# Two-layer transformer: forgetting, dilated and memory attention, gated FFN, RMS norms

A Trainium2 kernel in Tile, and a series of changes to it. Each change is traced through the code, then its result is given.

`trunk` runs `attention_phase` and `ffn_phase` for two layers, with activations held feature-major in two 512-column halves. Weights are streamed by `load_w`, which splits each into a float32r `hi` and a residual `lo`, and `mm3g` sums three PE products into one PSUM bank. ScalarE and VectorE evacuate banks and, with GpSimd, build the splits, the norms and the softmax. Inside `attention_phase`, `tc.manual_schedule(engines={mybir.EngineType.PE})` keeps PE in written order, and generators interleave norms and projections with attention. Tile orders all other work through data dependencies and through the slots of each tag, such as three `whi`, three `wlo`, four `wraw` and two `"p"` banks.

## The inputs

The reference program's inputs, by name, type and shape:

~~~text
x: float32 [1, 1024, 1024]
mem: float32 [1, 256, 1024]
norm_mix: float32 [2, 1024]
norm_mem: float32 [2, 1024]
norm_ffn: float32 [2, 1024]
w_in_fox: float32 [1, 1024, 2572]
b_forget: float32 [1, 12]
w_in_dil: float32 [1, 1024, 2560]
w_mem_kv: float32 [2, 1024, 512]
w_out: float32 [2, 1024, 1024]
w_up: float32 [2, 1024, 5632]
conv_w: float32 [2, 3, 5632]
conv_b: float32 [2, 5632]
w_down: float32 [2, 2816, 1024]
norm_final: float32 [1024]
~~~

## The kernel

This version passes the check below.

~~~python
import itertools
import concourse.bass as bass
from concourse import mybir
from concourse._compat import with_exitstack
F32 = mybir.dt.float32
R32 = mybir.dt.float32r
BF16 = mybir.dt.bfloat16
AF = mybir.ActivationFunctionType
ALU = mybir.AluOpType
AX = mybir.AxisListType
P = 128
T = 1024
KD = 8
NT = T // P
HT = 512
MT = 256
NMIX = 12
NPAIR = NMIX // 2
FFC = 22
GROUPS = [4, 4, 4, 4, 2, 4]
EPS = 1e-6
WC = 512
BIG = 3.0e38
@with_exitstack
def trunk(ctx, tc, a, out):
    nc = tc.nc
    sb = ctx.enter_context(tc.tile_pool(name="sb", bufs=1))
    pp = ctx.enter_context(tc.tile_pool(name="ps", bufs=1, space=bass.MemoryType.PSUM))
    dram = ctx.enter_context(tc.tile_pool(name="dram", bufs=1, space=bass.MemoryType.DRAM))
    def big(name, dt=R32):
        return sb.tile([P, 8, 2 * P], dt, tag="v", name=name, bufs=3)
    def qk(name, dt=R32):
        return sb.tile([P, T], dt, tag="qk", name=name, bufs=10)
    def ptt(name, shape, dt=R32):
        return sb.tile(shape, dt, tag="pt", name=name, bufs=6)
    def yt(name):
        return sb.tile([P, T], F32, tag="P", name=name, bufs=3)
    def tab(name):
        return sb.tile([P, T], F32, tag="tab", name=name, bufs=3)
    def sqt(name, dt=F32):
        return sb.tile([P, HT], dt, tag="sq", name=name, bufs=5)
    def small(name, w=4, tag="m", bufs=8):
        return sb.tile([P, w], F32, tag=tag, name=name, bufs=bufs)
    NB = {"s": 3, "p": 2, "tp": 2, "o": 1}
    def bank(tag, name="bk"):
        return pp.tile([P, HT], F32, tag=tag, name=name, bufs=NB[tag])
    def psp():
        return bank("p")
    rot = {}
    def bank_of(key, tags):
        rot[key] = rot.get(key, -1) + 1
        return bank(tags[rot[key] % len(tags)])
    ident = sb.tile([P, P], F32, name="ident")
    ones = sb.tile([P, P], F32, name="ones")
    identb = sb.tile([P, P], BF16, name="identb")
    trim = sb.tile([P, P], BF16, name="trim")
    gains = sb.tile([P, 7, KD], F32, name="gains")
    mhalf = sb.tile([P, 4], F32, name="mhalf")
    zero = sb.tile([P, MT], BF16, name="zero")
    nc.vector.memset(ones, 1.0)
    nc.vector.memset(mhalf, -0.5)
    nc.vector.memset(zero, 0.0)
    warm = small("warm")
    nc.scalar.activation(warm, mhalf, AF.Square)
    nc.scalar.dma_start(gains, a["gains"])
    nc.scalar.dma_start(ident, a["c_ident"])
    nc.scalar.dma_start(identb, a["c_identb"])
    nc.scalar.dma_start(trim, a["c_trim"])
    o_scr = [[dram.tile([P, T], F32, name=f"oscr{l}_{c}") for c in range(KD)] for l in range(2)]
    h_scr = [[dram.tile([P, HT], F32, name=f"hscr{c}_{h}") for h in range(2)] for c in range(KD)]
    c_scr = dram.tile([NMIX, T], F32, name="cscr")
    def move(dst, src):
        nc.sync.dma_start(dst.bitcast(F32) if dst.dtype == R32 else dst,
                          src.bitcast(F32) if src.dtype == R32 else src)
    def load_w(src, cols=1024):
        hi = sb.tile([P, 1024], R32, tag="whi", name="whi", bufs=3)
        lo = sb.tile([P, 1024], R32, tag="wlo", name="wlo", bufs=3)
        if len(src.shape) == 3:
            src = src.rearrange("p k n -> p (k n)")
        for c0 in range(0, cols, WC):
            w = slice(c0, min(cols, c0 + WC))
            n = w.stop - w.start
            raw = sb.tile([P, WC], F32, tag="wraw", name="wraw", bufs=4)
            nc.sync.dma_start(raw[:, :n], src[:, w])
            nc.scalar.copy(hi[:, w], raw[:, :n])
            nc.gpsimd.tensor_tensor(lo[:, w], raw[:, :n], hi[:, w].bitcast(F32), op=ALU.subtract)
        return hi, lo
    def x_tiles(half):
        return (sb.tile([P, KD, HT], R32, tag=f"xh{half}", name=f"xh{half}"),
                sb.tile([P, KD, HT], R32, tag=f"xl{half}", name=f"xl{half}"))
    def norm_rb(acc, psum, n=4):
        return list(norm_stages(acc, psum, n))[-1]
    def norm_stages(acc, psum, n=4):
        st = psum()
        for t in range(n):
            nc.tensor.matmul(st[:, t:t + 1], lhsT=acc[:, t * P:(t + 1) * P], rhs=ones[:, 0:1], start=True, stop=True)
        ms = small("nms")
        nc.vector.tensor_scalar(ms[:, :n], st[:, :n], 1.0 / T, EPS, op0=ALU.mult, op1=ALU.add)
        rs = small("nrs")
        nc.gpsimd.tensor_tensor(rs[:, :n], ms[:, :n], mhalf[:, :n], op=ALU.pow)
        dg = sqt("dg").rearrange("p (n q) -> p n q", n=4)
        nc.vector.tensor_tensor(dg[:, :n, :], ident.unsqueeze(1).to_broadcast([P, n, P]),
                                rs[:, :n].unsqueeze(2).to_broadcast([P, n, P]), op=ALU.mult)
        yield None
        rb = psum()
        nc.tensor.matmul(rb[:, :n * P], lhsT=ones, rhs=dg[:, :n, :], start=True, stop=True)
        yield rb
    def square_acc(acc, h, first, sq=None):
        w = h.shape[-1]
        if first:
            nc.scalar.activation(acc[:, :w], h, AF.Square)
            return
        sq = (sq or sqt)("sq")
        nc.scalar.activation(sq[:, :w], h, AF.Square)
        nc.vector.tensor_tensor(acc[:, :w], acc[:, :w], sq[:, :w], op=ALU.add)
    def norm_split(h_k, rb, gi, hi, lo):
        for k in range(KD):
            w = h_k(k).shape[-1]
            xn = sqt("xn")
            nc.vector.scalar_tensor_tensor(xn[:, :w], h_k(k), gains[:, gi, k:k + 1], rb[:, :w],
                                           op0=ALU.mult, op1=ALU.mult)
            nc.scalar.copy(hi(k), xn[:, :w])
            eng = nc.gpsimd if k % 2 else nc.vector
            eng.tensor_tensor(lo(k), xn[:, :w], hi(k).bitcast(F32), op=ALU.subtract)
    def mm3g(ps, whi, wlo, xhi, xlo, nk, cost=0, first=True, last=True):
        for k in range(nk):
            nc.tensor.matmul(ps, lhsT=whi(k), rhs=xhi(k), start=(first and k == 0), stop=False)
            nc.tensor.matmul(ps, lhsT=whi(k), rhs=xlo(k), start=False, stop=False)
            nc.tensor.matmul(ps, lhsT=wlo(k), rhs=xhi(k), start=False, stop=(last and k == nk - 1))
            yield 3 * cost
    def run(g):
        for _ in g:
            pass
    def mm3(*args):
        run(mm3g(*args))
    def cols(w, n=P):
        return lambda k: w[:, k * n:(k + 1) * n]
    def put_v(dst, ps):
        s = ps.rearrange("p (h d) -> p h d", h=2)
        f = dst.rearrange("p h (s d) -> p (h s) d", s=2)
        dh = f[:, 0::3, :]
        nc.scalar.copy(dh, s)
        nc.vector.tensor_tensor(f[:, 1:3, :], s, dh.bitcast(F32), op=ALU.subtract)
    def mem_norm(l):
        mh = [qk(f"mh{i}").rearrange("p (k t) -> p k t", k=4) for i in range(2)]
        ml = [qk(f"ml{i}").rearrange("p (k t) -> p k t", k=4) for i in range(2)]
        macc = sqt("macc")
        mT = [tab(f"mT{i}").rearrange("p (k t) -> p k t", k=4) for i in range(2)]
        for i in range(2):
            nc.sync.dma_start(mT[i], a["memT"][:, 4 * i:4 * i + 4, :])
        for k in range(KD):
            square_acc(macc, mT[k // 4][:, k % 4, :], k == 0)
        rb = norm_rb(macc, psp, 2)
        mhk, mlk = (lambda k: mh[k // 4][:, k % 4, :]), (lambda k: ml[k // 4][:, k % 4, :])
        norm_split(lambda k: mT[k // 4][:, k % 4, :], rb, 3 * l + 1, mhk, mlk)
        return mhk, mlk
    def mem_kv(l, mhk, mlk, kms, vm):
        for c in range(2):
            hi, lo = load_w(a["wkm"][l, c])
            ps = psp()
            mm3(ps[:, :MT], cols(hi), cols(lo), mhk, mlk, KD)
            t = sqt("kmn", R32).rearrange("p (x t) -> p x t", x=2)
            nc.scalar.copy(t[:, 0, :], ps[:, :MT])
            nc.vector.tensor_tensor(t[:, 1, :], ps[:, :MT], t[:, 0, :].bitcast(F32), op=ALU.subtract)
            for half in range(2):
                src = t[half * 64:half * 64 + 64, :, :]
                move(kms[c][0:64, :, half, :], src)
                move(kms[c][64:128, :, half, :], src)
            yield
        ps = [bank("s") for _ in range(2)]
        for i in range(2):
            hi, lo = load_w(a["wvm"][l, i])
            for t in range(2):
                ts_ = slice(t * P, (t + 1) * P)
                mm3(ps[t][:, :256], lambda k: mhk(4 * i + k)[:, ts_], lambda k: mlk(4 * i + k)[:, ts_],
                    cols(hi, 256), cols(lo, 256), 4, 0, i == 0, i == 1)
            yield
        for t in range(2):
            for pr in range(2):
                put_v(vm[:, t, 2 * pr:2 * pr + 2, :], ps[t][:, pr * P:(pr + 1) * P])
    X = [None, None]
    MEM = {}
    NEXT = []
    O = {}
    H = {}
    PART = {}
    KORD = list(range(NPAIR - 2)) + [NPAIR, NPAIR + 1, NPAIR - 2, NPAIR - 1]
    def h_tiles(half):
        if half == 0:
            t = [big("h0", F32).rearrange("p a b -> p (a b)").rearrange("p (n t) -> p n t", n=4) for _ in range(2)]
            H[0] = lambda n: t[n // 4][:, n % 4, :]
        else:
            t = big("h1", F32).rearrange("p a b -> p (a b)").rearrange("p (n t) -> p n t", n=4)
            u = [yt("h1").rearrange("p (n t) -> p n t", n=2) for _ in range(2)]
            H[1] = lambda n: t[:, n, :] if n < 4 else u[n // 2 - 2][:, n % 2, :]
    def load_h(l, n, half, dst=None):
        nc.sync.dma_start((dst or H[half])(n), a["xT"][:, n, half * HT:half * HT + HT] if l == 0 else h_scr[n][half])
    def load_o(l, half):
        if (l, half) in O:
            return O[l, half]
        oh, ol = O[l, half] = x_tiles(half)
        for c in KORD[:-1]:
            raw = sqt("oraw")
            nc.sync.dma_start(raw, o_scr[l][c][:, half * HT:half * HT + HT])
            nc.scalar.copy(oh[:, c, :], raw)
            nc.gpsimd.tensor_tensor(ol[:, c, :], raw, oh[:, c, :].bitcast(F32), op=ALU.subtract)
        return oh, ol
    def residual(ps, n, half, src=None):
        nc.vector.tensor_tensor(H[half](n), (src or H[half])(n), ps, op=ALU.add)
    def x_split(half, rb, gi):
        X[half] = x_tiles(half)
        xh, xl = X[half]
        norm_split(H[half], rb, gi, lambda k: xh[:, k, :], lambda k: xl[:, k, :])
    def out_final(l, half, acc, psum):
        oh, ol = O[l, half]
        c = NPAIR - 1
        hi, lo = load_w(a["wol"][l])
        for n in range(KD):
            ps = psum(n)
            mm3(ps, lambda k: cols(hi)(n), lambda k: cols(lo)(n), lambda k: oh[:, c, :], lambda k: ol[:, c, :], 1)
            residual(ps, n, half, PART[l] if half else None)
            square_acc(acc, H[half](n), n == 0)
            yield n
    def attention_phase(l):
        with tc.manual_schedule(engines={mybir.EngineType.PE}):
            if l == 0:
                z = small("z", NT * NMIX, "z", 1).rearrange("p (t h) -> p t h", t=NT)
                bfb = small("bfb", NMIX, "bfb", 1)
                nc.scalar.dma_start(bfb, a["bf"])
            vts = {}
            def proj_v(g):
                wf = (l == 0 and g == 0)
                n = 268 if wf else 256
                kb = 3 if wf else 4
                hl, tiles = [], []
                def half_of(half):
                    if half == 0:
                        if wf:
                            hl.extend(load_w(a["wvf"][:, 3 * i:min(3 * i + 3, KD), :], cols=n * min(3, KD - 3 * i))
                                      for i in range(3))
                        else:
                            hl.extend(load_w(a[f"wv{l}"][g, i]) for i in range(2))
                        tiles.extend(big("vt").rearrange("p t (h d) -> p t h d", h=2) for _ in range(2))
                        vts[2 * g], vts[2 * g + 1] = tiles
                    xh, xl = X[half]
                    for tt in range(4):
                        t = 4 * half + tt
                        ts_ = slice(tt * P, tt * P + P)
                        ps = psp()
                        yield from mm3g(ps[:, :n], lambda k: xh[:, k, ts_], lambda k: xl[:, k, ts_],
                                        lambda k: hl[k // kb][0][:, (k % kb) * n:(k % kb) * n + n],
                                        lambda k: hl[k // kb][1][:, (k % kb) * n:(k % kb) * n + n], KD, 113)
                        if wf:
                            nc.vector.tensor_tensor(z[:, t, :], ps[:, 256:268], bfb, op=ALU.add)
                        for pr in range(2):
                            put_v(tiles[pr][:, t, :, :], ps[:, pr * P:(pr + 1) * P])
                return half_of(0), half_of(1)
            def proj_fm(hl, half, rope):
                hi, lo = hl
                hs = slice(half * HT, half * HT + HT)
                xh, xl = X[half]
                ps = psp()
                yield from mm3g(ps, cols(hi), cols(lo), lambda k: xh[:, k, :], lambda k: xl[:, k, :], KD, 216)
                if not rope:
                    return ps, nc.vector
                q, qs = sqt("ropeq"), sqt("ropeqs")
                for b in range(4):
                    nc.scalar.copy(qs[32 * b:32 * b + 32, :], ps[32 * (b ^ 1):32 * (b ^ 1) + 32, :])
                nc.vector.tensor_tensor(q, ps, ropec[:, hs], op=ALU.mult)
                nc.gpsimd.tensor_tensor(qs, qs, ropes[:, hs], op=ALU.mult)
                nc.vector.tensor_tensor(q, q, qs, op=ALU.add)
                return q, nc.gpsimd
            def proj_q(wi, half, dst, rope):
                if half == 0:
                    dst["w" + str(wi)] = load_w(a[f"wq{l}"][wi])
                    dst["q"] = qk("qa"), qk("qb")
                src, eng = yield from proj_fm(dst["w" + str(wi)], half, rope)
                hs = slice(half * HT, half * HT + HT)
                for i, t in enumerate(dst["q"]):
                    r, o = slice(64 * i, 64 * i + 64), slice(64 - 64 * i, 128 - 64 * i)
                    nc.scalar.copy(t[r, hs], src[r, :])
                    eng.tensor_tensor(t[o, hs], src[r, :], t[r, hs].bitcast(F32), op=ALU.subtract)
            def proj_k(wi, half, dst, rope):
                if half == 0:
                    dst["w" + str(wi)] = load_w(a[f"wq{l}"][wi])
                    dst["k"], dst["kl"] = (qk("ka"), qk("kb")), qk("kl")
                src, eng = yield from proj_fm(dst["w" + str(wi)], half, rope)
                hs = slice(half * HT, half * HT + HT)
                for i, t in enumerate(dst["k"]):
                    r, o = slice(64 * i, 64 * i + 64), slice(64 - 64 * i, 128 - 64 * i)
                    nc.scalar.copy(t[r, hs], src[r, :])
                    move(t[o, hs], t[r, hs])
                    eng.tensor_tensor(dst["kl"][r, hs], src[r, :], t[r, hs].bitcast(F32), op=ALU.subtract)
            ops = {p: {} for p in range(NPAIR)}
            def proj_qk(p, half):
                yield from proj_q(2 + 2 * p, half, ops[p], l == 1)
                yield from proj_k(3 + 2 * p, half, ops[p], l == 1)
            def scores(y, m, qst, q2, kst, k2, i, nk, bias, tri):
                qs = slice(i * P, (i + 1) * P)
                npc = (nk + HT - 1) // HT
                for pc in range(npc):
                    c0, c1 = pc * HT, min(nk, pc * HT + HT)
                    s = bank("s")
                    mask = tri and pc == npc - 1
                    sw = s[:, :c1 - c0]
                    nc.tensor.matmul(sw, lhsT=qst[:, qs], rhs=kst[:, c0:c1], start=True, stop=False)
                    nc.tensor.matmul(sw, lhsT=q2[:, qs], rhs=k2[:, c0:c1], start=False, stop=not mask)
                    if mask:
                        nc.tensor.matmul(s[:, c1 - c0 - P:c1 - c0], lhsT=identb, rhs=trim, start=False, stop=True)
                    nc.vector.tensor_tensor_reduce(
                        out=y[:, c0:c1], in0=sw, in1=bias(c0, c1), scale=-0.125,
                        scalar=BIG if pc == 0 else m[:, pc - 1:pc],
                        op0=ALU.add, op1=ALU.min, accum_out=m[:, pc:pc + 1])
                nc.scalar.activation(y[:, :nk], y[:, :nk], AF.Exp, bias=m[:, npc - 1:npc], scale=-1.0,
                                     accum_out=m[:, 2:3])
                nc.vector.reciprocal(m[:, 3:4], m[:, 2:3])
                nc.vector.tensor_scalar(y[:, :nk], y[:, :nk], m[:, 3:4], None, op0=ALU.mult)
            def transpose_p(y, j0, nj, ph, pl):
                tp = bank("tp").rearrange("p (j q) -> p j q", j=4)
                for jj in range(nj):
                    j = j0 + jj
                    nc.tensor.transpose(tp[:, jj, :], y[:, j * P:(j + 1) * P], ident)
                nc.scalar.copy(ph, tp[:, :nj, :])
                nc.vector.tensor_tensor(pl, tp[:, :nj, :], ph.bitcast(F32), op=ALU.subtract)
            def fold(o, odd, c, half):
                rows = slice(64, 128) if odd else slice(0, 64)
                other = slice(0, 64) if odd else slice(64, 128)
                t = sqt("fold")
                nc.scalar.copy(t[rows, :], o[other, :])
                nc.vector.tensor_tensor(t[rows, :], o[rows, :], t[rows, :], op=ALU.add)
                if c == NPAIR - 1:
                    oh, ol = load_o(l, half)
                    nc.scalar.copy(oh[rows, c, :], t[rows, :])
                    nc.vector.tensor_tensor(ol[rows, c, :], t[rows, :], oh[rows, c, :].bitcast(F32), op=ALU.subtract)
                    return
                nc.sync.dma_start(o_scr[l][c][rows, half * HT:half * HT + HT], t[rows, :])
            def new_m():
                return small("m")
            def mem_attn(qms, kms, vm, fill):
                ys, pts = {}, {}
                seq = [(c, hh, i) for c in range(2) for hh in range(2) for i in range(NT // 2)]
                D = 1
                for s in range(len(seq) + D + 1):
                    if s < len(seq):
                        c, hh, i = seq[s]
                        y, m = sqt("ym").rearrange("p (x t) -> p x t", x=2), small("mm", 8, "mm", 3)
                        ps = bank("s").rearrange("p (x t) -> p x t", x=2)
                        for x in range(2):
                            q = qms[c][hh][:, i * MT + x * P:i * MT + x * P + P]
                            for r in range(2):
                                nc.tensor.matmul(ps[:, x, :], lhsT=q, rhs=kms[c][:, r, hh, :], start=(r == 0), stop=(r == 1))
                        nc.vector.tensor_reduce(m[:, 0:2], ps, axis=AX.X, op=ALU.max)
                        nc.vector.tensor_scalar(m[:, 2:4], m[:, 0:2], -0.125, None, op0=ALU.mult)
                        for x in range(2):
                            nc.scalar.activation(y[:, x, :], ps[:, x, :], AF.Exp, bias=m[:, 2 + x:3 + x], scale=0.125,
                                                 accum_out=m[:, 4 + x:5 + x])
                        nc.vector.reciprocal(m[:, 6:8], m[:, 4:6])
                        nc.vector.tensor_tensor(y, y, m[:, 6:8].unsqueeze(2).to_broadcast([P, 2, MT]), op=ALU.mult)
                        ys[s] = y
                    fill.at(s - len(seq) - D - 1)
                    fill.go(.6)
                    b = s - D - 1
                    if b >= 0:
                        c, hh, i = seq[b]
                        if i % 2 == 0:
                            o = bank("o")
                        q0 = (i % 2) * MT
                        pt = pts.pop(b)
                        for j in range(2):
                            for r in range(2):
                                nc.tensor.matmul(o[:, q0:q0 + MT], lhsT=vm[:, j, 2 * c + hh, :],
                                                 rhs=pt[:, r, :, j, :], start=(j == 0 and r == 0), stop=(j == 1 and r == 1))
                        if i % 2 == 1:
                            fold(o, hh == 1, NPAIR + c, i // 2)
                    fill.go(.1)
                    b = s - D
                    if 0 <= b < len(seq):
                        y = ys.pop(b)
                        tp = bank("tp").rearrange("p (x j q) -> p x j q", x=2, j=2)
                        for x in range(2):
                            for j in range(2):
                                nc.tensor.transpose(tp[:, x, j, :], y[:, x, j * P:(j + 1) * P], ident)
                        pt = pts[b] = ptt("ptm", [P, 2, 2, 2, P])
                        nc.scalar.copy(pt[:, 0], tp)
                        nc.vector.tensor_tensor(pt[:, 1], tp, pt[:, 0].bitcast(F32), op=ALU.subtract)
                    fill.go(.3)
            def out_part(half):
                oh, ol = load_o(l, half)
                if half == 0:
                    h_tiles(0)
                    dst = H[0]
                else:
                    hp = [qk("hp", F32).rearrange("p (n t) -> p n t", n=2) for _ in range(4)]
                    dst = PART[l] = lambda n: hp[n // 2][:, n % 2, :]
                for n in range(KD):
                    load_h(l, n, half, dst)
                for n in range(KD):
                    hi, lo = load_w(a["wo"][l, n])
                    ps = psp()
                    yield from mm3g(ps, lambda k: cols(hi)(KORD[k]), lambda k: cols(lo)(KORD[k]),
                                    lambda k: oh[:, KORD[k], :], lambda k: ol[:, KORD[k], :], KD - 1, 216)
                    nc.vector.tensor_tensor(dst(n), dst(n), ps, op=ALU.add)
            def out_last():
                acc = sqt("acc")
                for n in out_final(l, 0, acc, lambda n: psp()):
                    yield 648
                g = norm_stages(acc, psp)
                while True:
                    yield None
                    rb = next(g)
                    if rb is not None:
                        break
                x_split(0, rb, 3 * l + 2)
            def forget():
                cu = yt("cu")
                nc.scalar.dma_start(cu, a["c_cum"])
                w = NT * NMIX
                zf = z.rearrange("p t h -> p (t h)")
                e = [sqt(f"fz{i}")[:, :w] for i in range(4)]
                nc.vector.scalar_tensor_tensor(e[0], zf, -1.0, zf, op0=ALU.mult, op1=ALU.max)
                nc.scalar.activation(e[0], e[0], AF.Exp, scale=-1.0)
                nc.vector.tensor_scalar(e[1], e[0], 1.0, None, op0=ALU.add)
                nc.vector.tensor_scalar(e[2], e[1], -1.0, None, op0=ALU.add)
                nc.vector.tensor_tensor(e[0], e[0], e[2], op=ALU.subtract)
                nc.vector.reciprocal(e[2], e[1])
                nc.vector.tensor_tensor(e[0], e[0], e[2], op=ALU.mult)
                nc.scalar.activation(e[1], e[1], AF.Ln)
                nc.vector.tensor_tensor(e[0], e[0], e[1], op=ALU.add)
                lf = e[3]
                nc.vector.scalar_tensor_tensor(lf, zf, 0.0, e[0], op0=ALU.min, op1=ALU.subtract)
                yield None
                crow = yt("crow")
                for half in range(2):
                    ps = psp()
                    nt = 4 * half + 4
                    for t in range(nt):
                        c0 = max(t * P - half * HT, 0)
                        g0 = half * HT + c0 - t * P
                        nc.tensor.matmul(ps[:NMIX, c0:HT], lhsT=lf[:, t * NMIX:(t + 1) * NMIX],
                                         rhs=cu[:, g0:g0 + HT - c0], start=(t == 0), stop=(t == nt - 1))
                    nc.scalar.copy(crow[:NMIX, half * HT:half * HT + HT], ps[:NMIX, :])
                nc.sync.dma_start(c_scr, crow[:NMIX, :])
            class Fill:
                def __init__(self):
                    self.q, self.now, self.credit, self.rate = [], 0, 0.0, 0.0
                def add(self, gen, cst, dl, early=-1000, name=None):
                    self.q.append([gen, cst, dl, early, name])
                def at(self, now):
                    self.now, cum, self.rate = now, 0.0, 0.0
                    for it in self.q:
                        if it[3] > now:
                            break
                        cum += it[1]
                        self.rate = max(self.rate, cum / max(it[2] - now, 0.5))
                    self.credit = min(self.credit, 0.0)
                def go(self, frac):
                    self.credit += self.rate * frac
                    while self.credit > 0 and self.q and self.q[0][3] <= self.now:
                        self.step()
                def step(self):
                    cst = next(self.q[0][0], None)
                    if cst is None:
                        self.q.pop(0)
                    else:
                        self.credit -= cst
                        self.q[0][1] -= cst
                def need(self, name):
                    while any(it[4] == name for it in self.q):
                        self.step()
                def drain(self):
                    while self.q:
                        self.step()
            def x_load(half):
                hs = slice(half * HT, half * HT + HT)
                xs = []
                for k in range(0, KD, 2):
                    t = yt("xT") if half and k < 4 else ptt("xT", [P, T], F32)
                    t = t.rearrange("p (k t) -> p k t", k=2)
                    xs.append(t)
                    for kk in range(2):
                        nc.sync.dma_start(t[:, kk, :], a["xT"][:, k + kk, hs])
                return xs
            def x_norm(half, xs):
                acc = sqt("xacc")
                for k in range(KD):
                    square_acc(acc, xs[k // 2][:, k % 2, :], k == 0,
                               lambda name: sb.tile([P, HT], F32, tag="v", name=name, bufs=3))
                yield
                for rb in norm_stages(acc, psp):
                    yield
                X[half] = x_tiles(half)
                xh, xl = X[half]
                norm_split(lambda k: xs[k // 2][:, k % 2, :], rb, 0, lambda k: xh[:, k, :], lambda k: xl[:, k, :])
            none = iter(())
            xn = [none, none]
            if l == 0:
                MEM[0] = mem_norm(0)
                xn[0] = x_norm(0, x_load(0))
                next(xn[0])
            vk = big("vk").rearrange("p a b -> p (a b)")
            kms = [k.rearrange("p (x h t) -> p x h t", x=2, h=2) for k in (vk[:, T:], qk("km"))]
            vm = vk[:, :T].rearrange("p (t h d) -> p t h d", t=2, h=4)
            nx = NEXT[0] if l else none
            for i, _ in enumerate(mem_kv(l, *MEM[l], kms, vm)):
                if i:
                    next(xn[0], None)
                next(nx, None)
            run(nx)
            qmd = [{}, {}]
            for half in range(2):
                if l == 0 and half == 0:
                    xn[1] = x_norm(1, x_load(1))
                    next(xn[1])
                for c in range(2):
                    run(proj_q(c, half, qmd[c], False))
                    next(xn[1], None)
                run(xn[1])
            qms = [d["q"] for d in qmd]
            if l == 1:
                ropec, ropes, toep = tab("ropec"), tab("ropes"), tab("toep")
                nc.sync.dma_start(ropec, a["c_ropec"])
                nc.sync.dma_start(ropes, a["c_ropes"])
                nc.sync.dma_start(toep, a["c_toep"])
            fill = Fill()
            QK, V, OP = 48 * 216, 96 * 113, 168 * 216
            v0 = proj_v(0)
            if l == 0:
                f = forget()
                fill.add(v0[0], V, 0)
                fill.add(v0[1], V, 0)
                fill.add(f, 0, 0)
                fill.add(proj_qk(0, 0), QK, 0)
                fill.add(f, 0, 0)
                fill.add(proj_qk(0, 1), QK, 0)
            else:
                fill.add(proj_qk(0, 0), QK, 0)
                fill.add(proj_qk(0, 1), QK, 0)
                fill.add(v0[0], V, 0)
                fill.add(v0[1], V, 6, name=("vb", 0))
            mem_attn(qms, kms, vm, fill)
            while len(fill.q) > l:
                fill.step()
            for p in range(1, NPAIR):
                g = p // 2
                v = proj_v(g) if p % 2 == 0 else None
                fill.add(proj_qk(p, 0), QK, 16 * p - (1.5, 2.5)[l], 16 * p - 16, ("a", p))
                fill.add(proj_qk(p, 1), QK, 16 * p + (2.5, 1.5)[l], 16 * p - 16, ("b", p))
                if v:
                    fill.add(v[0], V, 16 * p + 2, 16 * p - 13, ("va", p))
                    fill.add(v[1], V, 16 * p + 6, 16 * p - 13, ("vb", p))
            fill.add(out_part(0), OP, 94, 83, "o0")
            fill.add(out_part(1), OP, 104, 84, "o1")
            seq = [(p, hh, i) for p in range(NPAIR) for hh in range(2) for i in range(NT)]
            st = {}
            D = 2
            def emit_s(s):
                p, hh, i = seq[s]
                qst, kst, kl = ops[p]["q"], ops[p]["k"], ops[p]["kl"]
                if i == 0 and l == 0:
                    cb = tab("cb")
                    nc.sync.dma_start(cb, c_scr[2 * p + hh:2 * p + hh + 1, :].to_broadcast([P, T]))
                    st["cb"] = cb
                if l == 0:
                    cb = st["cb"]
                    bias = lambda c0, c1: cb[:, c0:c1]
                else:
                    bias = lambda c0, c1: toep[:, (7 - i) * P + c0:(7 - i) * P + c1]
                y, m = yt("y"), new_m()
                rows = slice(64 * hh, 64 * hh + 64)
                scores(y, m, qst[hh], qst[hh][rows, :], kst[hh], kl[rows, :], i, (i + 1) * P, bias, l == 0)
                st["y", s] = y
            def emit_t(s):
                p, hh, i = seq[s]
                y = st.pop(("y", s))
                iw = slice((i % 2) * P, (i % 2 + 1) * P)
                for jb in range(i // 4 + 1):
                    key = ("pt", s // 2, jb)
                    if key not in st:
                        st[key] = (ptt("pth", [P, 4, MT]), ptt("ptl", [P, 4, MT]))
                    ph, pl = st[key]
                    nj = min(4, i + 1 - 4 * jb)
                    transpose_p(y, 4 * jb, nj, ph[:, :nj, iw], pl[:, :nj, iw])
            def emit_pv(s):
                p, hh, i = seq[s]
                qq = i // 2
                if qq % 2 == 0:
                    st["o"] = bank("o")
                o = st["o"]
                q0 = (qq % 2) * MT
                for j in range(i + 1):
                    off = P if j == i else 0
                    for x in range(2):
                        nc.tensor.matmul(o[:, q0 + off:q0 + MT], lhsT=vts[p][:, j, hh, :],
                                         rhs=st["pt", s // 2, j // 4][x][:, j % 4, off:MT],
                                         start=(j == 0 and x == 0), stop=(j == i and x == 1))
                if qq % 2 == 1:
                    fold(o, hh == 1, p, qq // 2)
            last = out_last()
            LAST = len(seq) - 5 + D + 1
            for s in range(len(seq) + D + 1):
                if s < len(seq):
                    p, i = s // 16, s % 16
                    if i in (0, 4):
                        fill.need(("ab"[i // 4], p))
                    fill.at(s)
                    emit_s(s)
                else:
                    fill.at(s)
                b = s - D - 1
                if b % 2 == 1:
                    fill.go(.6)
                    if b >= 0:
                        if b % 16 in (1, 5):
                            fill.need(("v" + "ab"[b % 16 // 4], b // 16))
                        emit_pv(b)
                    if s == LAST:
                        fill.need("o0")
                        while next(last, None) is not None:
                            fill.step()
                    fill.go(.1)
                else:
                    fill.go(.5)
                if 0 <= s - D < len(seq):
                    emit_t(s - D)
                if s in (LAST + 2, LAST + 3):
                    next(last, None)
                fill.go(0.30 if b % 2 == 1 else 0.50)
            fill.drain()
    def ffn_phase(l):
        UP = ["s", "tp", "s", "tp", "s"]
        DN = ["p", "p", "o"]
        ALL = ["p", "p", "o", "s", "tp", "s", "tp", "s"]
        cw = small("cw", 2 * FFC * 4, "cw", 1).rearrange("p (c j) -> p c j", j=4)
        nc.sync.dma_start(cw, a["cw"][:, l])
        def norm_later(half, acc, gi):
            for rb in norm_stages(acc, psp):
                yield
            x_split(half, rb, gi)
        def normed(half, acc, gi):
            x_split(half, norm_rb(acc, psp), gi)
        h_tiles(1)
        acc = sqt("acc")
        run(out_final(l, 1, acc, lambda n: bank_of("all", ALL)))
        normed(1, acc, 3 * l + 2)
        up_st = {}
        def up_half(ci, half):
            if half == 0:
                t = tab("gate") if ci % 2 else qk("val", F32)
                up_st[ci] = load_w(a["wu"][l, ci]) + (t, small("edge", 2, "edge", 4))
            hi, lo, t, e = up_st[ci]
            w = lambda i: cw[:, ci, i:i + 1]
            ps = bank_of("up", UP)
            xh, xl = X[half]
            mm3(ps, cols(hi), cols(lo), lambda k: xh[:, k, :], lambda k: xl[:, k, :], KD)
            o = half * HT
            nc.scalar.activation(t[:, o:o + HT], ps, AF.Identity, bias=w(3), scale=w(2))
            for d in (1, 2):
                nc.vector.scalar_tensor_tensor(t[:, o + d:o + HT], ps[:, :HT - d], w(2 - d), t[:, o + d:o + HT],
                                               op0=ALU.mult, op1=ALU.add)
            if half == 0:
                nc.vector.tensor_copy(e, ps[:, HT - 2:])
            else:
                for d in (1, 2):
                    nc.vector.scalar_tensor_tensor(t[:, o:o + d], e[:, 2 - d:], w(2 - d), t[:, o:o + d],
                                                   op0=ALU.mult, op1=ALU.add)
        def gate(j):
            v, g = up_st.pop(2 * j)[2], up_st.pop(2 * j + 1)[2]
            nc.scalar.activation(g, g, AF.Silu)
            nc.gpsimd.tensor_tensor(v, v, g, op=ALU.mult)
            gh = qk("gh")
            gl = ptt("gl", [P, T])
            nc.scalar.copy(gh, v)
            nc.vector.tensor_tensor(gl, v, gh.bitcast(F32), op=ALU.subtract)
            return gh, gl
        def up(j):
            todo = [(2 * j + s, half) for s in range(2) for half in range(2)]
            if j == 0:
                todo = [(0, 0), (1, 0), (2, 0), (0, 1), (1, 1)]
            elif j == 1:
                todo = [(2, 1), (3, 0), (3, 1)]
            for ci, half in todo:
                up_half(ci, half)
            return gate(j)
        base = [sum(GROUPS[:i]) for i in range(len(GROUPS))]
        def down(gi, gt, last):
            G = GROUPS[gi]
            nb = 8 // G
            ws = {}
            def w_of(n, half):
                b = n // nb
                if (b, half) not in ws:
                    ws[b, half] = load_w(a["wd"][l, base[gi] + b])
                hi, lo = ws[b, half]
                o0 = (n % nb) * G
                return (lambda k: cols(hi)(o0 + k)), (lambda k: cols(lo)(o0 + k))
            def one(n, half):
                hs = slice(half * HT, half * HT + HT)
                ps = bank_of("all", ALL) if last else bank_of("dn", DN)
                whi, wlo = w_of(n, half if last else 0)
                mm3(ps, whi, wlo, lambda k: gt[k][0][:, hs], lambda k: gt[k][1][:, hs], G)
                residual(ps, n, half)
            if not last:
                for n in range(KD):
                    for half in range(2):
                        one(n, half)
                return
            for half in range(2):
                hs = slice(half * HT, half * HT + HT)
                acc = sqt("acc")
                for n in range(KD):
                    one(n, half)
                    square_acc(acc, H[half](n), n == 0)
                    if l == 0:
                        nc.sync.dma_start(h_scr[n][half], H[half](n))
                if l == 0:
                    if half == 0:
                        normed(half, acc, 3)
                    else:
                        NEXT.append(norm_later(1, acc, 3))
                    continue
                rb = norm_rb(acc, psp)
                for k in range(KD):
                    nc.vector.scalar_tensor_tensor(H[half](k), H[half](k), gains[:, 6, k:k + 1], rb,
                                                   op0=ALU.mult, op1=ALU.mult)
                    nc.sync.dma_start(out[:, k, hs], H[half](k))
        gts, j = [], 0
        for gi, G in enumerate(GROUPS):
            gts.append([])
            for x in range(G):
                gts[gi].append(up(j))
                j += 1
                if gi and x == (G - 1 if gi == len(GROUPS) - 1 else 0):
                    down(gi - 1, gts[gi - 1], False)
        if l == 0:
            MEM[1] = mem_norm(1)
        down(len(GROUPS) - 1, gts[-1], True)
    for l in range(2):
        attention_phase(l)
        ffn_phase(l)
def _layouts(i):
    import ml_dtypes
    import numpy as np
    f = {k: np.asarray(v) for k, v in i.items()}
    c = lambda v: np.ascontiguousarray(v)
    def fm(w, n):
        return w.reshape(KD, P, n, P).transpose(2, 1, 0, 3).reshape(n, P, KD * P)
    def nat(w):
        n = w.shape[1]
        return w.reshape(2, 4, P, n).transpose(0, 2, 1, 3).reshape(2, P, 4 * n)
    r = {}
    r["xT"] = c(f["x"][0].T.reshape(KD, P, T).transpose(1, 0, 2))
    r["memT"] = c(f["mem"][0].T.reshape(KD, P, MT).transpose(1, 0, 2))
    for l, w in ((0, f["w_in_fox"][0]), (1, f["w_in_dil"][0])):
        q, k, v, qm = w[:, 0:768], w[:, 768:1536], w[:, 1536:2304], w[:, -256:]
        qc, kc, mc = fm(q, 6), fm(k, 6), fm(qm, 2)
        r[f"wq{l}"] = c(np.concatenate([mc] + [x[p:p + 1] for p in range(6) for x in (qc, kc)], 0))
        r[f"wv{l}"] = c(np.stack([nat(v[:, g * 256:(g + 1) * 256]) for g in range(3)], 0))
        if l == 0:
            wvf = np.concatenate([v[:, :256], w[:, 2304:2316]], 1)
            r["wvf"] = c(wvf.reshape(KD, P, 268).transpose(1, 0, 2))
    r["bf"] = c(np.broadcast_to(f["b_forget"][0][None, :], (P, NMIX)))
    kv = f["w_mem_kv"]
    r["wkm"] = c(np.stack([fm(kv[l][:, :256], 2) for l in range(2)], 0))
    r["wvm"] = c(np.stack([nat(kv[l][:, 256:]) for l in range(2)], 0))
    r["wo"] = c(np.stack([fm(f["w_out"][l], 8) for l in range(2)], 0))
    lp = NPAIR - 1
    r["wol"] = c(f["w_out"][:, lp * P:(lp + 1) * P, :])
    wu = np.stack([fm(f["w_up"][l], 2 * FFC) for l in range(2)], 0)
    r["wu"] = c(wu.reshape(2, 2, FFC, P, KD * P).transpose(0, 2, 1, 3, 4).reshape(2, 2 * FFC, P, KD * P))
    wd = []
    for l in range(2):
        w, base, row = f["w_down"][l], 0, []
        for G in GROUPS:
            nb = 8 // G
            blk = w[base * P:(base + G) * P].reshape(G, P, 8 // nb, nb, P).transpose(2, 1, 3, 0, 4)
            row.append(blk.reshape(8 // nb, P, KD * P))
            base += G
        wd.append(np.concatenate(row, 0))
    r["wd"] = c(np.stack(wd, 0))
    cwb = np.concatenate([f["conv_w"], f["conv_b"][:, None, :]], 1)
    r["cw"] = c(cwb.reshape(2, 4, 2, FFC, P).transpose(4, 0, 3, 2, 1).reshape(P, 2, 2 * FFC, 4))
    gs = [f["norm_mix"][0], f["norm_mem"][0], f["norm_ffn"][0], f["norm_mix"][1], f["norm_mem"][1], f["norm_ffn"][1],
          f["norm_final"]]
    r["gains"] = c(np.stack(gs, 0).reshape(7, KD, P).transpose(2, 0, 1))
    r["c_ident"] = np.eye(P, dtype=np.float32)
    r["c_identb"] = np.eye(P).astype(ml_dtypes.bfloat16)
    qi, ki = np.arange(P)[:, None], np.arange(P)[None, :]
    r["c_trim"] = np.where(ki > qi, -1e30, 0.0).astype(ml_dtypes.bfloat16)
    r["c_cum"] = np.where(np.arange(T)[None, :] >= qi, -8.0, 0.0).astype(np.float32)
    inv = (np.float32(1.0) / np.power(np.float32(10000.0), np.arange(0, 64, 2, dtype=np.float32) / np.float32(64)))
    ang = np.arange(T, dtype=np.float32)[:, None] * inv.astype(np.float32)[None, :]
    cs, sn = np.cos(ang).astype(np.float32).T, np.sin(ang).astype(np.float32).T
    r["c_ropec"] = c(np.concatenate([cs] * 4, 0))
    r["c_ropes"] = c(np.concatenate([-sn, sn, -sn, sn], 0))
    d = ((7 - np.arange(8))[None, :, None] * P + qi[:, :, None] - np.arange(P)[None, None, :]).reshape(P, T)
    n = np.zeros(d.shape)
    for win, dil in ((128, 1), (512, 4), (2048, 16)):
        n += (d >= 0) & (d % dil == 0) & (d <= win)
    r["c_toep"] = np.where(n > 0, 8.0 * np.log(np.maximum(n, 1)), -1e30).astype(np.float32)
    return r
def kernel(**inputs):
    import numpy as np
    import concourse.bacc as bacc
    import concourse.tile as tile
    from concourse.bass_utils import run_bass_kernel_spmd
    nc = bacc.Bacc("TRN2", target_bir_lowering=False, num_devices=1, dynamic_dma_scratch_size=1024)
    arrays, args = {}, {}
    for name, v in _layouts(inputs).items():
        arrays[f"in_{name}"] = v
        args[name] = nc.dram_tensor(f"in_{name}", v.shape, mybir.dt.from_np(v.dtype), kind="ExternalInput").ap()
    out = nc.dram_tensor("out_0", (P, KD, T), F32, kind="ExternalOutput").ap()
    with tile.TileContext(nc) as tc:
        trunk(tc, args, out)
    r = run_bass_kernel_spmd(nc, [arrays], core_ids=[0])
    got = r.results[0]["out_0"]
    return np.ascontiguousarray(got.transpose(1, 0, 2).reshape(T, T).T)[None]
~~~

## The check

Each version is built for the chip and then run in the instruction-level simulator with its race detector on. The run must end, and the outputs must be finite and agree with the reference within bounds. A version can fail by a data race (a PSUM bank conflict among them), a semaphore race, a deadlock, NaN or inf, wrong values, a read of memory that it has not written, or a refusal by the build. The simulator fills memory that was never written with NaN and refuses most reads of bytes that still belong to an earlier tile. Tile gives a tile its slot at its first write; tiles of one tag take their slots in the order in which the code first writes them, while other ready work may be reordered; a deadlock over slots is found when the kernel is built.

## Change 1, to the kernel above

~~~diff
--- before.py
+++ after.py
@@ -167,7 +167,7 @@
                 move(kms[c][0:64, :, half, :], src)
                 move(kms[c][64:128, :, half, :], src)
             yield
-        ps = [bank("s") for _ in range(2)]
+        ps = [psp() for _ in range(2)]
         for i in range(2):
             hi, lo = load_w(a["wvm"][l, i])
             for t in range(2):
~~~

The two value-projection accumulators that `mem_kv` holds across its `wvm` loop now come from tag `"p"`, through `psp()`, instead of tag `"s"`. Two things are to be checked: whether `rb` in `norm_stages`, stepped through `xn[0]` at the yield between the two passes, can get a `"p"` bank, and whether the layer-1 steps of `NEXT[0]` free their `"p"` banks before both `ps` tiles need them.

`NB` gives tag `"p"` two banks. In layer 0, after the two of `mem_norm`, its tiles are first written in this order: the two key `ps`, `st`, `ps[0]`, `ps[1]`, `rb`. The key banks are emptied into `kmn` and `st` by the `ms` read, so the first `wvm` pass puts `ps[0]` and `ps[1]` in the two slots. The yield after that pass resumes `xn[0]`, and the matmul into `rb` wants a third bank.

Both `ps` banks are held until `put_v`, which follows the second pass. `manual_schedule` keeps PE in written order, so the second pass's matmuls stand behind `rb`'s matmul. `rb` waits for `put_v`, `put_v` for the second pass, and the second pass for `rb`. The circle is closed.

In layer 1 `NEXT[0]` steps from the first yield, so `rb` is written before the `wvm` passes. `ps[1]` waits for its bank, whose readers are `norm_split`'s VectorE instructions, which need no later matmul. That place holds; the build deadlocks on layer 0.

Verdict: it deadlocks.

Result: the version deadlocked.

~~~text
DeadlockException: Deadlock detected!
Tile sq_457 (needed by I-458, InstActivation from kernel.py::114) is waiting for a slot of tag 'v' of pool 'sb' (bufs=3); all of that tag's slots are held by sq_451, sq_454, vk_226.
Tile bk_359 (needed by I-360, InstMatmult from kernel.py::106) is waiting for a slot of tag 'p' of pool 'ps' (bufs=2); all of that tag's slots are held by bk_323, bk_324.
Tile cw_17420 (needed by I-17421, InstDMACopy from kernel.py::634) is waiting for a slot of tag 'cw' (without tag= or offset=, a tile's tag is its name) of pool 'sb' (bufs=1); all of that tag's slots are held by cw_6302.
Tile whi_672 (needed by I-676, InstTensorCopy from kernel.py::85) is waiting for a slot of tag 'whi' (without tag= or offset=, a tile's tag is its name) of pool 'sb' (bufs=3); all of that tag's slots are held by whi_361, whi_472, whi_524.
[cut]
~~~

## Change 2, to the kernel above

~~~diff
--- before.py
+++ after.py
@@ -122,11 +122,11 @@
             nc.scalar.copy(hi(k), xn[:, :w])
             eng = nc.gpsimd if k % 2 else nc.vector
             eng.tensor_tensor(lo(k), xn[:, :w], hi(k).bitcast(F32), op=ALU.subtract)
-    def mm3g(ps, whi, wlo, xhi, xlo, nk, cost=0, first=True, last=True):
+    def mm3g(ps, whi, wlo, xhi, xlo, nk, cost=0):
         for k in range(nk):
-            nc.tensor.matmul(ps, lhsT=whi(k), rhs=xhi(k), start=(first and k == 0), stop=False)
+            nc.tensor.matmul(ps, lhsT=whi(k), rhs=xhi(k), start=(k == 0), stop=False)
             nc.tensor.matmul(ps, lhsT=whi(k), rhs=xlo(k), start=False, stop=False)
-            nc.tensor.matmul(ps, lhsT=wlo(k), rhs=xhi(k), start=False, stop=(last and k == nk - 1))
+            nc.tensor.matmul(ps, lhsT=wlo(k), rhs=xhi(k), start=False, stop=(k == nk - 1))
             yield 3 * cost
     def run(g):
         for _ in g:
@@ -167,17 +167,15 @@
                 move(kms[c][0:64, :, half, :], src)
                 move(kms[c][64:128, :, half, :], src)
             yield
-        ps = [bank("s") for _ in range(2)]
-        for i in range(2):
-            hi, lo = load_w(a["wvm"][l, i])
-            for t in range(2):
-                ts_ = slice(t * P, (t + 1) * P)
-                mm3(ps[t][:, :256], lambda k: mhk(4 * i + k)[:, ts_], lambda k: mlk(4 * i + k)[:, ts_],
-                    cols(hi, 256), cols(lo, 256), 4, 0, i == 0, i == 1)
+        hl = [load_w(a["wvm"][l, i]) for i in range(2)]
+        for t in range(2):
+            ps = psp()
+            ts_ = slice(t * P, (t + 1) * P)
+            mm3(ps[:, :256], lambda k: mhk(k)[:, ts_], lambda k: mlk(k)[:, ts_],
+                lambda k: cols(hl[k // 4][0], 256)(k % 4), lambda k: cols(hl[k // 4][1], 256)(k % 4), KD)
+            for pr in range(2):
+                put_v(vm[:, t, 2 * pr:2 * pr + 2, :], ps[:, pr * P:(pr + 1) * P])
             yield
-        for t in range(2):
-            for pr in range(2):
-                put_v(vm[:, t, 2 * pr:2 * pr + 2, :], ps[t][:, pr * P:(pr + 1) * P])
     X = [None, None]
     MEM = {}
     NEXT = []
~~~

`mem_kv` now loads both `wvm` blocks first and computes each value tile as one eight-step accumulation in a `psp()` bank, evacuated before its yield, and `mm3g` loses `first` and `last`. Two things are to be checked: whether the `"p"` banks rotate without a circular wait among `ps`, `st` and `rb`, and whether both pairs in `hl` fit the `whi` and `wlo` slots until their last matmul.

After `mem_norm`, layer 0 first writes `"p"` tiles in this order: `ps` for c = 0, for c = 1, `st`, `ps` for t = 0, `rb`, `ps` for t = 1. When `rb` comes, `st` has been emptied by the `ms` read. `rb` then stays until `norm_split`, and t = 1 takes the bank that `put_v` emptied before the yield. In layer 1 `rb` precedes t = 0, which takes the bank that `kmn` emptied; t = 1 follows `put_v`. Every release is a ScalarE or VectorE read of matmuls earlier on PE, so two banks suffice.

Four weight pairs pass over three `whi` and `wlo` slots. `hl[1]` takes the slot of c = 0's pair, whose last matmul is earlier on PE. Both `hl` pairs live into t = 1, and the norm steps between load no weights.

`k // 4` and `k % 4` walk the eight blocks in order, with `start` at k = 0 and `stop` at k = 7. No other call passes `first` or `last`.

Verdict: it passes the check.

Result: the version passed the check.

## Change 3, to the kernel above

~~~diff
--- before.py
+++ after.py
@@ -154,9 +154,11 @@
         mhk, mlk = (lambda k: mh[k // 4][:, k % 4, :]), (lambda k: ml[k // 4][:, k % 4, :])
         norm_split(lambda k: mT[k // 4][:, k % 4, :], rb, 3 * l + 1, mhk, mlk)
         return mhk, mlk
-    def mem_kv(l, mhk, mlk, kms, vm):
+    def mem_w(l, i):
+        return load_w(a["wkm"][l, i] if i < 2 else a["wvm"][l, i - 2])
+    def mem_kv(l, mhk, mlk, kms, vm, ws):
         for c in range(2):
-            hi, lo = load_w(a["wkm"][l, c])
+            hi, lo = ws[c] if c < len(ws) else mem_w(l, c)
             ps = psp()
             mm3(ps[:, :MT], cols(hi), cols(lo), mhk, mlk, KD)
             t = sqt("kmn", R32).rearrange("p (x t) -> p x t", x=2)
@@ -169,7 +171,7 @@
             yield
         ps = [bank("s") for _ in range(2)]
         for i in range(2):
-            hi, lo = load_w(a["wvm"][l, i])
+            hi, lo = ws[2 + i] if 2 + i < len(ws) else mem_w(l, 2 + i)
             for t in range(2):
                 ts_ = slice(t * P, (t + 1) * P)
                 mm3(ps[t][:, :256], lambda k: mhk(4 * i + k)[:, ts_], lambda k: mlk(4 * i + k)[:, ts_],
@@ -493,27 +495,36 @@
                 norm_split(lambda k: xs[k // 2][:, k % 2, :], rb, 0, lambda k: xh[:, k, :], lambda k: xl[:, k, :])
             none = iter(())
             xn = [none, none]
+            ws = []
             if l == 0:
                 MEM[0] = mem_norm(0)
+                ws = [mem_w(0, i) for i in range(2)]
                 xn[0] = x_norm(0, x_load(0))
                 next(xn[0])
+                ws += [mem_w(0, i) for i in range(2, 4)]
+                xs1 = x_load(1)
             vk = big("vk").rearrange("p a b -> p (a b)")
             kms = [k.rearrange("p (x h t) -> p x h t", x=2, h=2) for k in (vk[:, T:], qk("km"))]
             vm = vk[:, :T].rearrange("p (t h d) -> p t h d", t=2, h=4)
             nx = NEXT[0] if l else none
-            for i, _ in enumerate(mem_kv(l, *MEM[l], kms, vm)):
+            for i, _ in enumerate(mem_kv(l, *MEM[l], kms, vm, ws)):
                 if i:
                     next(xn[0], None)
                 next(nx, None)
             run(nx)
             qmd = [{}, {}]
+            v0 = proj_v(0)
             for half in range(2):
                 if l == 0 and half == 0:
-                    xn[1] = x_norm(1, x_load(1))
+                    xn[1] = x_norm(1, xs1)
                     next(xn[1])
                 for c in range(2):
                     run(proj_q(c, half, qmd[c], False))
-                    next(xn[1], None)
+                    if c and l == 0 and half == 0:
+                        next(xn[1])
+                        for i, _ in enumerate(v0[0]):
+                            if i == 11:
+                                next(xn[1])
                 run(xn[1])
             qms = [d["q"] for d in qmd]
             if l == 1:
@@ -523,10 +534,8 @@
                 nc.sync.dma_start(toep, a["c_toep"])
             fill = Fill()
             QK, V, OP = 48 * 216, 96 * 113, 168 * 216
-            v0 = proj_v(0)
             if l == 0:
                 f = forget()
-                fill.add(v0[0], V, 0)
                 fill.add(v0[1], V, 0)
                 fill.add(f, 0, 0)
                 fill.add(proj_qk(0, 0), QK, 0)
~~~

Layer 0 now loads all four `mem_kv` weights and `xs1` ahead of `mem_kv`, and runs `v0[0]` between the two halves of the memory-query projections. Two things are to be checked: whether the fourth pair in `ws` can get `whi` and `wlo` slots without a circular wait, and whether the three pairs of `proj_v(0)` can get theirs while `qmd` keeps its weights for half 1.

Each `load_w` takes one `whi` and one `wlo` slot of three. `ws[0]` to `ws[2]` fill them, and `ws[3]` waits for `ws[0]`'s slot, released by the matmuls of c = 0. Those read `ws[0]`, `mhk` and `mlk`, all produced by earlier code, so this wait runs one way and the fourth pair gets its slots.

`proj_q(c, 0, ...)` then stores two pairs in `dst["w" + str(wi)]`, and `qmd` keeps both for half 1. That leaves one slot. The first step of `v0[0]` calls `load_w` three times, since `wf` gives `kb = 3`. `hl[0]` takes the last slot, and the copy that first writes `hi` of `hl[1]` finds none.

The first value tile needs `hl[1]` at k = 3. The two query pairs are next read in half 1, which stands behind all of `v0[0]` on PE under `manual_schedule`. `hl[0]` is read by every tile up to the end of `v0[1]`. Five pairs are wanted over three slots and no holder can finish, so the build deadlocks.

Verdict: it deadlocks.

Result: the version deadlocked.

~~~text
DeadlockException: Deadlock detected!
Tile cw_17420 (needed by I-17421, InstDMACopy from kernel.py::643) is waiting for a slot of tag 'cw' (without tag= or offset=, a tile's tag is its name) of pool 'sb' (bufs=1); all of that tag's slots are held by cw_6302.
Tile whi_575 (needed by I-579, InstTensorCopy from kernel.py::85) is waiting for a slot of tag 'whi' (without tag= or offset=, a tile's tag is its name) of pool 'sb' (bufs=3); all of that tag's slots are held by whi_472, whi_513, whi_565.
Tile wraw_1106 (needed by I-1107, InstDMACopy from kernel.py::84) is waiting for a slot of tag 'wraw' (without tag= or offset=, a tile's tag is its name) of pool 'sb' (bufs=4); all of that tag's slots are held by wraw_577, wraw_581, wraw_587, wraw_591.
[cut]
~~~

## Change 4, to the kernel above

~~~diff
--- before.py
+++ after.py
@@ -154,9 +154,11 @@
         mhk, mlk = (lambda k: mh[k // 4][:, k % 4, :]), (lambda k: ml[k // 4][:, k % 4, :])
         norm_split(lambda k: mT[k // 4][:, k % 4, :], rb, 3 * l + 1, mhk, mlk)
         return mhk, mlk
-    def mem_kv(l, mhk, mlk, kms, vm):
+    def mem_w(l, i):
+        return load_w(a["wkm"][l, i] if i < 2 else a["wvm"][l, i - 2])
+    def mem_kv(l, mhk, mlk, kms, vm, ws):
         for c in range(2):
-            hi, lo = load_w(a["wkm"][l, c])
+            hi, lo = ws[c] if c < len(ws) else mem_w(l, c)
             ps = psp()
             mm3(ps[:, :MT], cols(hi), cols(lo), mhk, mlk, KD)
             t = sqt("kmn", R32).rearrange("p (x t) -> p x t", x=2)
@@ -169,7 +171,7 @@
             yield
         ps = [bank("s") for _ in range(2)]
         for i in range(2):
-            hi, lo = load_w(a["wvm"][l, i])
+            hi, lo = ws[2 + i] if 2 + i < len(ws) else mem_w(l, 2 + i)
             for t in range(2):
                 ts_ = slice(t * P, (t + 1) * P)
                 mm3(ps[t][:, :256], lambda k: mhk(4 * i + k)[:, ts_], lambda k: mlk(4 * i + k)[:, ts_],
@@ -493,15 +495,19 @@
                 norm_split(lambda k: xs[k // 2][:, k % 2, :], rb, 0, lambda k: xh[:, k, :], lambda k: xl[:, k, :])
             none = iter(())
             xn = [none, none]
+            ws = []
             if l == 0:
                 MEM[0] = mem_norm(0)
+                ws = [mem_w(0, i) for i in range(2)]
                 xn[0] = x_norm(0, x_load(0))
                 next(xn[0])
+                ws += [mem_w(0, i) for i in range(2, 3)]
+                xs1 = x_load(1)
             vk = big("vk").rearrange("p a b -> p (a b)")
             kms = [k.rearrange("p (x h t) -> p x h t", x=2, h=2) for k in (vk[:, T:], qk("km"))]
             vm = vk[:, :T].rearrange("p (t h d) -> p t h d", t=2, h=4)
             nx = NEXT[0] if l else none
-            for i, _ in enumerate(mem_kv(l, *MEM[l], kms, vm)):
+            for i, _ in enumerate(mem_kv(l, *MEM[l], kms, vm, ws)):
                 if i:
                     next(xn[0], None)
                 next(nx, None)
@@ -509,7 +515,7 @@
             qmd = [{}, {}]
             for half in range(2):
                 if l == 0 and half == 0:
-                    xn[1] = x_norm(1, x_load(1))
+                    xn[1] = x_norm(1, xs1)
                     next(xn[1])
                 for c in range(2):
                     run(proj_q(c, half, qmd[c], False))
~~~

Layer 0 now loads three of the four `mem_kv` weights and the second half of `x`, as `xs1`, before `mem_kv` starts. Two things are to be checked: whether the three pairs in `ws` and the later `mem_w(0, 3)` get `whi`, `wlo` and `wraw` slots without a circular wait, and whether `xs1` fits the `pt` and `P` slots while the tiles of `x_load(0)` are live.

`whi` and `wlo` have three slots each, and `ws[0]` to `ws[2]` take exactly three. `mem_w(0, 3)` is called in the second `wvm` pass and takes `ws[0]`'s slot, whose last reader is the key matmul of c = 0, earlier on PE. The query pairs then follow `ws[1]` and `ws[2]`, whose matmuls are also earlier. `proj_v(0)` asks for three pairs only after both query halves have run, so every holder it waits for has its last matmul ahead on PE. A load uses two of four `wraw` tiles, freed by its copy and subtract. No wait turns back.

`x_load(0)` writes four `pt` tiles. For half 1, `x_load` takes `yt` where `k < 4`, so `xs1` is two `P` tiles and two `pt` tiles: six of six `pt` and two of three `P`. The next users, `ptm` and `cu`, come after both `norm_split` calls have read them.

`2 + i < len(ws)` selects `ws[2]`, then `mem_w(0, 3)`, which is `wvm` block 1, so the operands match.

Verdict: it passes the check.

Result: the version passed the check.

## Change 5, on top of change 4

~~~diff
--- before.py
+++ after.py
@@ -161,13 +161,11 @@
             hi, lo = ws[c] if c < len(ws) else mem_w(l, c)
             ps = psp()
             mm3(ps[:, :MT], cols(hi), cols(lo), mhk, mlk, KD)
-            t = sqt("kmn", R32).rearrange("p (x t) -> p x t", x=2)
-            nc.scalar.copy(t[:, 0, :], ps[:, :MT])
-            nc.vector.tensor_tensor(t[:, 1, :], ps[:, :MT], t[:, 0, :].bitcast(F32), op=ALU.subtract)
-            for half in range(2):
-                src = t[half * 64:half * 64 + 64, :, :]
-                move(kms[c][0:64, :, half, :], src)
-                move(kms[c][64:128, :, half, :], src)
+            for h in range(2):
+                src = ps[h * 64:h * 64 + 64, :MT]
+                for r in (slice(0, 64), slice(64, 128)):
+                    nc.scalar.copy(kms[c][r, 0, h, :], src)
+                    nc.vector.tensor_tensor(kms[c][r, 1, h, :], src, kms[c][r, 0, h, :].bitcast(F32), op=ALU.subtract)
             yield
         ps = [bank("s") for _ in range(2)]
         for i in range(2):
@@ -513,13 +511,18 @@
                 next(nx, None)
             run(nx)
             qmd = [{}, {}]
+            v0 = proj_v(0)
             for half in range(2):
                 if l == 0 and half == 0:
                     xn[1] = x_norm(1, xs1)
                     next(xn[1])
                 for c in range(2):
                     run(proj_q(c, half, qmd[c], False))
-                    next(xn[1], None)
+                    if c and l == 0 and half == 0:
+                        next(xn[1])
+                        for i, _ in enumerate(v0[0]):
+                            if i == 11:
+                                next(xn[1])
                 run(xn[1])
             qms = [d["q"] for d in qmd]
             if l == 1:
@@ -529,10 +532,8 @@
                 nc.sync.dma_start(toep, a["c_toep"])
             fill = Fill()
             QK, V, OP = 48 * 216, 96 * 113, 168 * 216
-            v0 = proj_v(0)
             if l == 0:
                 f = forget()
-                fill.add(v0[0], V, 0)
                 fill.add(v0[1], V, 0)
                 fill.add(f, 0, 0)
                 fill.add(proj_qk(0, 0), QK, 0)
~~~

`mem_kv` now writes `kms` from `ps` with ScalarE copies and VectorE subtracts instead of through `kmn` and DMAs, and layer 0 runs `v0[0]` between the memory-query halves. Two things are to be checked: whether subtracts whose `ps` and `kms` inputs start at different partitions are legal and correct, and whether `proj_v(0)` can get three `whi` and `wlo` pairs while `qmd` keeps its weights for half 1.

Each new subtract reads one PSUM input, `src`, and one SBUF input, `kms[c][r, 0, h, :]`. Their starts differ when `h` and `r` name different halves. The Trainium skill ("VectorE: DVE Perf Modes") ties the hang to two SBUF inputs in different quadrants and the compiler's refusal to SBUF inputs at different start partitions, and here there is only one SBUF input. Both row halves receive head `h`, with its `hi` at index 0 and its residual at index 1, the values the moves delivered. That place holds.

After `mem_kv`, `proj_q(0, 0, ...)` and `proj_q(1, 0, ...)` load two pairs, and `qmd` keeps them for half 1. Of three `whi` slots one is left. `v0[0]` starts with three `load_w` calls: `hl[0]` takes that slot, and `hl[1]`'s first `nc.scalar.copy` has none.

The first value tile reads `hl[1]` at k = 3, so `v0[0]` stops there. The query pairs wait for half 1, behind `v0[0]` in PE's written order, and `hl[0]` is needed through `v0[1]`. All three holders wait on the stopped matmul: a deadlock at build.

Verdict: it deadlocks.

Result: the version deadlocked.

~~~text
DeadlockException: Deadlock detected!
Tile cw_17424 (needed by I-17425, InstDMACopy from kernel.py::641) is waiting for a slot of tag 'cw' (without tag= or offset=, a tile's tag is its name) of pool 'sb' (bufs=1); all of that tag's slots are held by cw_6304.
Tile whi_577 (needed by I-581, InstTensorCopy from kernel.py::85) is waiting for a slot of tag 'whi' (without tag= or offset=, a tile's tag is its name) of pool 'sb' (bufs=3); all of that tag's slots are held by whi_474, whi_515, whi_567.
Tile wraw_1108 (needed by I-1109, InstDMACopy from kernel.py::84) is waiting for a slot of tag 'wraw' (without tag= or offset=, a tile's tag is its name) of pool 'sb' (bufs=4); all of that tag's slots are held by wraw_579, wraw_583, wraw_589, wraw_593.
[cut]
~~~
